# Two-layer hybrid diffusion transformer with attention and grouped mixture-of-experts blocks

A Trainium2 kernel in Tile, and a series of changes to it. Each change is traced through the code, then its result is given.

The kernel keeps the residual stream transposed in `xT` and streams the large weights through a 43-slot SBUF arena, in the order in which the host code appends blocks to `plan`. In `moe` the 32 experts are walked in 16 pairs: `gather` picks up to 64 tokens per expert with a one-hot matmul, `up`, `gate` and `down` run the expert, and `combine` multiplies the weighted result by the transposed one-hot matrix and adds it to `xT`. One pair's `combine` runs while the next pair is being computed, and an If at pair 5 handles experts with more than 64 tokens. Matmuls write PSUM banks of tags A, B, C and G, two buffers each; the vector and scalar engines evacuate them into rotating rows of tags p, x, t, q, s and e. Tile derives the semaphores from the order of the code, and the PE order is fixed by hand inside `tc.manual_schedule(engines=PE)`.

## The inputs

The reference program's inputs, by name, type and shape:

~~~text
x: float32 [1, 256, 1024]
c: float32 [1, 1024]
ctx: float32 [1, 256, 1024]
c_ctx: float32 [1024]
mod_w: float32 [2, 1024, 6144]
mod_b: float32 [2, 6144]
norm_g: float32 [2, 2, 1024]
final_g: float32 [1024]
win_w_qkv: float32 [1, 1024, 1536]
win_sink: float32 [1, 16]
win_w_o: float32 [1, 1024, 1024]
diff_w_qkv: float32 [1, 1024, 3072]
diff_lambda: float32 [1, 4, 64]
diff_subln_g: float32 [1, 128]
diff_w_o: float32 [1, 1024, 1024]
pool_w_group: float32 [0, 4, 256, 256]
pool_b_group: float32 [0, 1024]
pool_scale: float32 [0, 1024]
rwkv_mu: float32 [0, 2, 6, 1024]
rwkv_w_rkv: float32 [0, 3, 1024, 1024]
rwkv_w0: float32 [0, 2, 1024]
rwkv_w_a1: float32 [0, 2, 1024, 64]
rwkv_w_a2: float32 [0, 2, 64, 1024]
rwkv_a0: float32 [0, 2, 1024]
rwkv_a_a1: float32 [0, 2, 1024, 64]
rwkv_a_a2: float32 [0, 2, 64, 1024]
rwkv_g1: float32 [0, 1024, 128]
rwkv_g2: float32 [0, 128, 1024]
rwkv_k_k: float32 [0, 1024]
rwkv_k_a: float32 [0, 1024]
rwkv_r_k: float32 [0, 16, 64]
rwkv_ln_w: float32 [0, 1024]
rwkv_ln_b: float32 [0, 1024]
rwkv_w_o: float32 [0, 1024, 1024]
moe_wg: float32 [2, 1024, 4]
moe_bg: float32 [2, 4]
moe_we: float32 [2, 1024, 32]
moe_be: float32 [2, 32]
moe_w_up: float32 [2, 32, 1024, 1024]
moe_w_down: float32 [2, 32, 512, 1024]
~~~

## The kernel

This version passes the check below. Parts that the changes do not touch are left out, as marked.

~~~python
import itertools
import math
from functools import partial
from contextlib import ExitStack
import numpy as np
import concourse.bass as bass
import concourse.tile as tile
from concourse import mybir
from concourse.masks import make_identity
F32 = mybir.dt.float32
F32R = mybir.dt.float32r
BF = mybir.dt.bfloat16
I32 = mybir.dt.int32
U32 = mybir.dt.uint32
AF = mybir.ActivationFunctionType
OP = mybir.AluOpType
AX = mybir.AxisListType
PSUM = bass.MemoryType.PSUM
PE = {mybir.EngineType.PE}
FOUR = {mybir.EngineType.PE, mybir.EngineType.DVE, mybir.EngineType.Activation, mybir.EngineType.Pool}
D = 1024
KT = D // 128
SEQ = 256
CTX = 256
HD = 64
GRID_W = 64
ROPE_BASE = 10000.0
EPS = 1e-6
N_GROUPS = 4
PER_GROUP = 8
NE = N_GROUPS * PER_GROUP
FF = 512
CAP = 64
SLOTS = 43
ATT0 = 6
ATT1 = 4
LAG0 = 2
WHOLE = ((), (0, 1))
FILL1 = ((1, 1, 1, 0), (0, 1, 1, 0))
QM = (1, 3, 5, 7)
MODS = range(0, 24, 3)
LATE = (0,) * 4 + (4,) * 4 + (3,) * 4 + (1,) * 4 + (0,) * 8
IF_AT = 5
HOLD = 3
BIG = 1e30
RSQRT = float(0x5F3759DF)
def hybrid_dit(tc, a, out):
    with ExitStack() as ctx:
        _hybrid_dit(ctx, tc, a, out)
def _hybrid_dit(ctx, tc, a, out):
# ... lines 51 to 53 left out
    nc.alloc_sbuf_tensor("arena", [128, SLOTS * 1024], F32)
    places = [[nc.alloc_sbuf_tensor_at(f"slot{c}{i}", [128, 1024], dt, offset=base + 4096 * i).ap()
               for c, dt in (("f", F32), ("r", F32R))] for i in range(SLOTS)]
    const = ctx.enter_context(tc.tile_pool(name="const", bufs=1))
    pool = ctx.enter_context(tc.tile_pool(name="act", bufs=1))
    psum = ctx.enter_context(tc.tile_pool(name="psum", bufs=1, space=PSUM))
    uid = [0]
    def nm(s):
        uid[0] += 1
        return f"{s}_{uid[0]}"
    BANKS = {"A": 2, "B": 2, "C": 2, "G": 2}
    def bank(tag):
        return psum.tile([128, 512], F32, name=nm("ps"), tag=f"ps{tag}", bufs=BANKS[tag])
    ROWS = {"p": 1, "x": 2, "t": 2, "q": 2, "s": 2, "e": 4}
    turns = dict.fromkeys(ROWS, 0)
    extra = {tag: [] for tag in ROWS}
    def row(tag, shape=(128, 512), dt=F32):
        more = extra[tag]
        i = turns[tag] % (ROWS[tag] + len(more))
        turns[tag] += 1
        if i < ROWS[tag]:
            return pool.tile(list(shape), dt, name=nm("row"), tag=f"row{tag}", bufs=ROWS[tag])
        v = more[i - ROWS[tag]][:shape[0], :int(np.prod(shape[1:]))]
        if dt != F32:
            v = v.bitcast(dt)
        if len(shape) == 3:
            v = v.rearrange("p (a b) -> p a b", a=shape[1])
        return v
    def tiny(tag, shape, dt=F32, bufs=4):
        n = int(np.prod(shape[1:]))
        v = pool.tile([128, n], dt, name=nm("ty"), tag=f"ty{tag}", bufs=bufs)
# ... lines 85 to 87 left out
    def small(shape, dt=F32):
        n = int(np.prod(shape[1:]))
        n = 4 if n <= 4 else 32
        t = pool.tile([128, n], dt, name=nm("s"), tag=f"s{n}_{dt}", bufs=8 if dt == F32 else 2)
        v = t[:shape[0], :int(np.prod(shape[1:]))]
        if len(shape) == 3:
            v = v.rearrange("p (a b) -> p a b", a=shape[1])
        return v
    free = list(range(SLOTS))
    class Slot:
        def __init__(self, recent=False):
            assert free, "no slot left"
            self.s = free.pop(-1 if recent else 0)
        def f(self, *shape, which=0):
            v = places[self.s][which]
            if shape:
                names = "abcd"[:len(shape)]
                v = v.rearrange(f"p ({' '.join(names)}) -> p {' '.join(names)}", **dict(zip(names, shape)))
            return v
        def r(self, *shape):
            return self.f(*shape, which=1)
        def free(self):
            free.append(self.s)
            self.s = None
    class Ring:
        def __init__(self, n):
            self.slots = [Slot() for _ in range(n)]
            self.i = 0
        def __call__(self):
            s = self.slots[self.i % len(self.slots)]
            self.i += 1
            return s
        def free(self):
            for s in self.slots:
                s.free()
    class Extra:
        def __init__(self):
            self.slots = [Slot() for _ in range(3)]
            rows = [s.f(2, 512)[:, h] for s in self.slots for h in range(2)]
            for tag, v in zip("eettps", rows):
                extra[tag].append(v)
        def free(self):
            for s in self.slots:
                s.free()
            for v in extra.values():
                v.clear()
    rooms = [Extra()]
    plan = []
    class Stream:
        def __init__(self):
            self.ready = []
            self.pos = 0
        def ahead(self, n):
            while len(self.ready) < n and self.pos < len(plan):
                self.one()
        def one(self):
# ... lines 144 to 148 left out
            self.ready.append((s, v))
        def next(self):
            if not self.ready:
                self.one()
            return self.ready.pop(0)
    stream = Stream()
    def plan_mod(l, third, halves, k):
        w = a["mod_w"][l, k * 128:(k + 2) * 128]
        for h in halves:
            for q in range(2):
                c0 = third * 2048 + q * 1024 + h * 512
                plan.append((w[:, c0:c0 + 512].rearrange("(q p) n -> p q n", p=128), (2, 512)))
    def plan_cols(src, c0, ks=range(0, KT, 2)):
        for k in ks:
            plan.append((src[k * 128:(k + 2) * 128, c0:c0 + 512].rearrange("(q p) n -> p q n", p=128), (2, 512)))
    def plan_out(src):
        for n in range(4):
            for k in range(0, KT, 4):
                plan.append((src[k * 128:(k + 4) * 128, n * 256:(n + 1) * 256].rearrange("(q p) n -> p q n", p=128),
                             (4, 256)))
    def plan_experts(l):
        for p in range(NE // 2):
            for k in range(KT):
                for s in range(2):
                    plan.append((a["moe_w_up"][l, 2 * p + s, k * 128:(k + 1) * 128, :], (1024,)))
            for k in range(4):
                for s in range(2):
                    w = a["moe_w_down"][l, 2 * p + s]
                    if p + 1 < NE // 2:
                        plan.append((w[k * 128:(k + 1) * 128, :], (1024,)))
                    else:
                        plan.append((w[:, k * 256:(k + 1) * 256].rearrange("(q p) n -> p q n", p=128), (4, 256)))
    late_cols = [(c, h, k) for c in (3, 2, 4, 5) for h in range(2) for k in range(0, KT, 2)]
    def plan_late(n):
        for _ in range(n):
            c, h, k = late_cols.pop(0)
            c0 = c * 1024 + h * 512
            plan.append((a["mod_w"][1, k * 128:(k + 2) * 128, c0:c0 + 512].rearrange("(q p) n -> p q n", p=128),
                         (2, 512)))
    wq0, wq1 = a["win_w_qkv"][0], a["diff_w_qkv"][0]
    mod_steps = [(m // 3, m % 3, (0, 1), k) for m in range(1, 4) for k in range(0, KT, 2)]
    for d in range(4):
        for k in range(0, KT, 4):
# ... lines 192 to 195 left out
        plan_cols(wq0, 1024, (2 * d,))
    todo = list(mod_steps)
    for c in range(2):
        for k in range(4):
            plan_cols(wq0, 512 * c, (2 * k,))
            if 4 * c + k in QM:
                plan_mod(*todo.pop(0))
    while todo:
        plan_mod(*todo.pop(0))
    plan_out(a["win_w_o"][0])
    plan_experts(0)
    for i, c0 in enumerate((2048, 2560, 1024, 0, 1536, 512)):
        for j, k in enumerate(range(0, KT, 2)):
            plan_cols(wq1, c0, (k,))
            plan_late(LATE[4 * i + j])
    for k in range(KT):
        plan.append((a["diff_w_o"][0, k * 128:(k + 1) * 128, :], (1024,)))
    plan_experts(1)
    rows_a = row("s", (128, 128))
    rows_b = row("s", (25, 128))
    nc.scalar.dma_start(rows_b[8:16], a["c"].rearrange("o (k p) -> (o k) p", p=128))
    nc.scalar.dma_start(rows_b[16:24], a["c_ctx"].rearrange("(k p) -> k p", p=128))
# ... lines 218 to 220 left out
    for t in range(4):
        src = a["x"] if t < 2 else a["ctx"]
        xt = Slot()
        nc.sync.dma_start(xt.f(), src[0, (t % 2) * 128:(t % 2 + 1) * 128, :])
        x_nat.append(xt)
    nc.scalar.dma_start(rows_a[0:96], a["mod_b"].rearrange("l (k p) -> (l k) p", p=128))
# ... lines 227 to 251 left out
    sink_n = const.tile([128, 16], F32, name="sink_n")
    nc.sync.dma_start(sink_n, bass.AP(tensor=a["win_sink"].tensor, offset=a["win_sink"].offset,
                                      ap=[[0, 128], [1, 16]]))
    ident = const.tile([128, 128], F32, name="ident")
    make_identity(nc, ident)
    ident2 = const.tile([128, 64], F32, name="ident2")
    ve.tensor_tensor(ident2, ident[:, 0:64], ident[:, 64:128], op=OP.add)
    ones = const.tile([128, 128], F32, name="ones")
    ve.memset(ones, 1.0)
    ident_b = const.tile([128, 128], BF, name="ident_b")
    ve.tensor_copy(ident_b, ident)
    ones_b = const.tile([128, 128], BF, name="ones_b")
# ... lines 264 to 268 left out
    before_b = const.tile([128, 128], BF, name="before_b")
    ve.tensor_scalar(before_b, diff_f, 0.0, None, op0=OP.is_gt)
    mask_b = []
    for t, op in enumerate((OP.is_gt, OP.is_lt)):
        m = const.tile([128, 128], BF, name=f"mask_b{t}")
# ... lines 274 to 277 left out
    idx1 = const.tile([128, CAP], F32, name="idx1")
    ve.tensor_copy(idx1, idx_i)
    down4 = const.tile([128, 4], F32, name="down4")
    ve.tensor_scalar(down4, idx1[:, 0:4], -1.0, 5.0, op0=OP.mult, op1=OP.add)
    va = homes[0].v[:, 836:964]
    vb = const.tile([128, 25], F32, name="vb")
# ... lines 284 to 296 left out
    keep = const.tile([128, 48], F32, name="keep")
# ... lines 298 to 301 left out
    subln = const.tile([128, 1], F32, name="subln")
    lam_init = 0.8 - 0.6 * math.exp(-0.3)
    ve.tensor_scalar(subln, vb[:, 24:25], 1.0 - lam_init, None, op0=OP.mult)
    nsink = const.tile([128, 16], F32, name="nsink")
    ve.tensor_scalar(nsink, sink_n, -1.0, None, op0=OP.mult)
    nlam = const.tile([128, 1], F32, name="nlam")
    mods = [const.tile([128, 6, KT, 2], F32, name=f"mod{l}") for l in range(2)]
    scl = [[const.tile([128, KT, 2], F32, name=f"scl{l}_{n}") for n in range(2)] for l in range(2)]
    mod_acc = []
    def mod_step(tag="G"):
        l, third, halves, k = mod_steps.pop(0)
        if k == 0 and halves[0] == 0:
            mod_acc[:] = [bank(tag)]
        acc = mod_acc[0]
        ws = [(2 * h + q, stream.next()) for h in halves for q in range(2)]
        for kk in range(2):
            for j, w in ws:
                pe.matmul(acc[32 * j:32 * j + 32, :], cs[:, k + kk, :], w[1][:, kk, :],
                          start=(k + kk == 0), stop=(k + kk == KT - 1))
        for _, w in ws:
            w[0].free()
        if k + 2 == KT:
            h0, nh = halves[0], len(halves)
            hb = slice(64 * h0, 64 * (h0 + nh))
            return partial(mod_finish, l, third, halves, hb, acc)
    def mod_finish(l, third, halves, hb, acc):
        h0, nh = halves[0], len(halves)
        sb = row("q")
        ve.tensor_copy(sb[hb], acc[hb])
        tp = bank("G")
        for b in range(4):
            pe.transpose(tp[:, b * 64 * nh:(b + 1) * 64 * nh], sb[hb, b * 128:(b + 1) * 128], ident[hb, hb])
        tv = tp[:, 0:256 * nh].rearrange("p (b h q r) -> p h b q r", b=4, h=nh, q=2)
        for q in range(2):
            c = third * 2 + q
            k0 = l * 48 + c * 8
            for i, h in enumerate(halves):
                hs = slice(4 * h, 4 * h + 4)
                ve.tensor_tensor(mods[l][:, c, hs, :], tv[:, i, :, q, 0:2],
                                 va[:, k0 + 4 * h:k0 + 4 * h + 4].unsqueeze(2).to_broadcast([128, 4, 2]), op=OP.add)
            for n, chunk in ((0, 1), (1, 4)):
                if chunk == c:
                    g0 = 96 + (l * 2 + n) * 8
                    hs = slice(4 * h0, 4 * (h0 + nh))
                    ve.scalar_tensor_tensor(scl[l][n][:, hs], mods[l][:, c, hs], 1.0,
                                            va[:, g0 + 4 * h0:g0 + 4 * (h0 + nh)].unsqueeze(2)
                                            .to_broadcast([128, 4 * nh, 2]), op0=OP.add, op1=OP.mult)
    def mod_quarter(d):
# ... lines 350 to 357 left out
        return acc
    def mod_quarter_finish(d, acc):
        sb = row("q")
        ve.tensor_copy(sb[:, 0:256], acc[:, 0:256])
# ... lines 362 to 373 left out
    def mod_run(n):
        for _ in range(n):
            done = mod_step()
            if done:
                done()
    x_slots = [Slot(recent=True) for _ in range(KT // 2)]
    xT = [x_slots[k // 2].f(2, 512)[:, k % 2] for k in range(KT)]
    def rsqrt_of(ss, scale, n, dst):
# ... lines 382 to 385 left out
        for i in range(3):
# ... lines 387 to 389 left out
            ve.scalar_tensor_tensor(o, t, 1.5, y, op0=OP.add, op1=OP.mult)
    def spread(ri, n):
        dg = row("q")
        ps = bank("G")
        for r in reversed(range(n // 256)):
            for t in (2 * r, 2 * r + 1):
                ts = slice(t * 128, (t + 1) * 128)
                if t % 2:
                    se.activation(dg[:, ts], ident, AF.Copy, scale=ri[:, t:t + 1])
                else:
                    ve.tensor_scalar(dg[:, ts], ident, ri[:, t:t + 1], None, op0=OP.mult)
            rs = slice(r * 256, (r + 1) * 256)
            pe.matmul(ps[:, rs], ones, dg[:, rs], start=True, stop=True)
        return ps
    class Norm:
# ... lines 405 to 421 left out
        def take(self):
            parts, self.parts = self.parts, []
            return parts
        def sums(self, last=True, parts=None):
            nt = self.n // 128
            first = self.ps is None
            self.ps = self.ps or bank("G")
            parts = self.take() if parts is None else parts
            for i, s in enumerate(parts):
                for t in range(nt):
                    pe.matmul(self.ps[:, t:t + 1], s[:, t * 128:(t + 1) * 128], ones[:, 0:1],
                              start=(first and t == 0), stop=(last and i == len(parts) - 1 and t == nt - 1))
                first = False
        def rinv(self, ri):
            if self.parts:
                self.sums()
            nt = self.n // 128
            rsqrt_of(self.ps[:, :nt], 1.0 / D, nt, ri)
            return ri
    def gated_add(l, n, k, ps, ncol):
        g = mods[l][:, 3 * n + 2]
        for r in range(ncol // 256):
            sl = slice(r * 256, (r + 1) * 256)
            ve.scalar_tensor_tensor(xT[k][:, sl], ps[:, sl], g[:, k, r:r + 1], xT[k][:, sl],
                                    op0=OP.mult, op1=OP.add)
    split_i = [0]
    def split(s, v, shape, eng=None):
        hi, lo = Slot(), Slot()
        hv, lv = hi.r(*shape), lo.r(*shape)
        se.activation(hv, v, AF.Copy)
        def rest():
            split_i[0] += 1
            (eng or (ge if split_i[0] % 3 == 0 else ve)).tensor_tensor(lv, v, hv.bitcast(F32), op=OP.subtract)
            s.free()
# ... lines 456 to 459 left out
        def __init__(self, hT, tiles, ws=None, pre=None, banks="AB"):
            self.hT, self.tiles, self.ws, self.pre = hT, tiles, ws, pre
            self.ps = {t: bank(banks[i // 2]) for i, t in enumerate(tiles)}
            self.k = 0
            self.it = None
# ... lines 465 to 482 left out
        def steps(self, n):
            self.it = self.it or self.run()
            for _ in range(n * len(self.tiles)):
                next(self.it)
            return self.ps
    def proj(hT, tiles, ws=None):
        return Proj(hT, tiles, ws).steps(KT // 2)
    def rope(dst, ps, t, nh):
        n = nh * HD
        u, w = row("p"), row("x")
# ... lines 493 to 501 left out
        ge.tensor_tensor(dst, u[:, :n], w[:, :n], op=OP.add)
    def roped(ps, t, nh):
        o = row("t")
        n = nh * HD
# ... lines 506 to 510 left out
    def flip(srcs, c):
        ps = bank("G")
        for j, x in enumerate(srcs):
            pe.transpose(ps[:, j * 128:(j + 1) * 128], x[:, c:c + 128], ident)
        return ps[:, :len(srcs) * 128]
    lower, upper = slice(0, 64), slice(64, 128)
    def stack(dst, ps, half):
        hb, ob = (lower, upper) if half == 0 else (upper, lower)
        se.activation(dst[hb], ps[hb], AF.Copy)
        ve.tensor_tensor(dst[ob], ps[hb], dst[hb].bitcast(F32), op=OP.subtract)
# ... lines 521 to 526 left out
    ss0 = const.tile([128, 4], F32, name="ss0")
    ri0 = const.tile([128, 4], F32, name="ri0")
# ... lines 529 to 534 left out
    xr = [xs_[k // 2].f(2, 512)[:, k % 2] for k in range(KT)]
    def x_turned(ks):
        for k in ks:
            ps = bank("C")
            for t in range(4):
                pe.transpose(ps[:, t * 128:(t + 1) * 128], x_nat[t].f()[:, k * 128:(k + 1) * 128], ident)
            se.activation(xT[k], ps, AF.Copy)
    def x_scaled(ks):
        for k in ks:
            ve.tensor_tensor(xr[k], xT[k], rib, op=OP.mult)
    def first_h(ks):
        sh = mods[0][:, 0]
        res = []
# ... lines 548 to 564 left out
    def kv_split(eng):
        ws.append(split(*stream.next(), (2, 512), eng))
        ws[-1][2]()
# ... lines 568 to 680 left out
    def probs0(hp, t, st):
# ... lines 682 to 684 left out
        PT, PC = PT0[hp][:2], PT0[hp][2]
# ... lines 686 to 704 left out
    def out0(hp):
        PT, PC = PT0[hp][:2], PT0[hp][2]
# ... lines 707 to 740 left out
    def logit_bias(l, nr):
# ... lines 742 to 746 left out
        lb = const.tile([128, nr, 36], F32, name=f"lb{l}")
# ... lines 748 to 752 left out
        return lb
    def part(v, c0, nt, n):
        return v[:, c0:c0 + nt * n].rearrange("p (t n) -> p t n", t=nt)
    class Post:
        def __init__(self, l, nt, lb=None):
# ... lines 758 to 774 left out
            self.norm = Norm(self.T, 2 if nr == 2 else 4, ge, tags="s" if nr == 2 else "st")
            self.lT = bank("G")
            self.wslot = Slot()
            self.ws = self.wslot.f()[:, 0:nr * KT * 36].rearrange("p (r k n) -> p r k n", r=nr, k=KT)
            for r in range(nr):
                ve.tensor_tensor(self.ws[:, r], wr[l], scl[l][1][:, :, r:r + 1].to_broadcast([128, KT, 36]), op=OP.mult)
            homes[l].slot.free()
            self.slots = [[Slot() for _ in range(1 if t in WHOLE[l] else 2)] for t in range(nt)]
            self.tok = [[s.r() if len(g) > 1 else s.f() for s in g] for g in self.slots]
            self.xa, self.xs, self.banks, self.finals = {}, {}, {}, []
        def add(self, k):
            self.norm.add(k)
            self.scaled(k)
# ... lines 788 to 797 left out
        def logit(self, k):
# ... lines 799 to 802 left out
            else:
                b = 64 * (k % 2)
                pe.matmul(self.lT[b:b + 36, 0:256], self.ws[:, 0, k, :], xT[k][:, 0:256], start=(k < 2),
                          stop=(k > KT - 3))
        def flip(self, h, tags, ks=range(4)):
            for t in range(self.nt):
                if ks[0] == 0:
# ... lines 810 to 828 left out
        def logits(self):
            l, nt = self.l, self.nt
            ls = row("x")
            for b in range(2):
                copied = se.activation(ls[0:36, b * 256:(b + 1) * 256], self.lT[64 * b:64 * b + 36, 0:256], AF.Copy)
            self.ri = self.norm.rinv(const.tile([128, nt], F32, name=f"ri{l}", tag="ri"))
            if self.finals:
                with tc.issue_after(copied.ins):
                    for k in range(KT):
                        self.scaled(k)
            lps = bank("G")
            self.work = row("e")
            lg = part(self.work, 0, nt, 36)
            for t in range(nt):
                for b in range(3 - self.nr):
                    c0 = t * 128 + 256 * b
                    pe.matmul(lps[:, t * 36:(t + 1) * 36], ls[0:36, c0:c0 + 128], ident[0:36, 0:36], start=(b == 0),
                              stop=(b == 2 - self.nr))
            for f in self.finals:
                f()
            for t in range(nt):
                ve.scalar_tensor_tensor(lg[:, t, :], lps[:, t * 36:(t + 1) * 36], self.ri[:, t:t + 1],
                                        self.lb[:, t // 2, :], op0=OP.mult, op1=OP.add)
            self.wslot.free()
            return lg
        def shift(self, t, eng):
            if self.nr == 1:
                return
            if t == 2:
                self.rr = small([128, 2])
                ve.reciprocal(self.rr, self.ri[:, 2:4])
            for h in range(2):
                hs = slice(h * 512, (h + 1) * 512)
                raw, db, rr = self.slots[t][-1].f()[:, hs], self.db.f()[:, hs], self.rr[:, t - 2:t - 1]
                if eng is ge:
                    f = row("x")
                    se.activation(f, db, AF.Copy, scale=rr)
                    ge.tensor_tensor(raw, raw, f, op=OP.add)
                else:
                    ve.scalar_tensor_tensor(raw, db, rr, raw, op0=OP.mult, op1=OP.add)
                if len(self.tok[t]) > 1:
                    hi, lo = (v[:, hs] for v in self.tok[t])
                    se.activation(hi, raw, AF.Copy)
                    ve.tensor_tensor(lo, raw, hi.bitcast(F32), op=OP.subtract)
            if t == 3:
                self.db.free()
    def moe(l, nt, post, after, finish):
        T = nt * 128
        with tc.manual_schedule(engines=PE):
            lg = post.logits()
        post.shift(2, ge)
        lgg, le = lg[:, :, 0:4], lg[:, :, 4:36]
        gm, fi = small([128, nt]), small([128, nt])
        ve.tensor_reduce(gm, lgg, axis=AX.X, op=OP.max)
        first = small([128, nt, 4])
        ve.tensor_tensor(first, lgg, gm.unsqueeze(2).to_broadcast([128, nt, 4]), op=OP.is_equal)
        ve.tensor_tensor(first, first, down4[:, None, :].to_broadcast([128, nt, 4]), op=OP.mult)
        ve.tensor_reduce(fi, first, axis=AX.X, op=OP.max)
        pen = small([128, nt, 4])
        ve.tensor_tensor(pen, first, fi.unsqueeze(2).to_broadcast([128, nt, 4]), op=OP.is_equal)
        ve.tensor_scalar(pen, pen, BIG, -BIG, op0=OP.mult, op1=OP.add)
        lem = part(post.work, 144, nt, NE)
        ve.tensor_tensor(lem.rearrange("p t (g e) -> p t g e", g=4), le.rearrange("p t (g e) -> p t g e", g=4),
                         pen.unsqueeze(3).to_broadcast([128, nt, 4, 8]), op=OP.add)
        top, pos, posf = small([128, nt, 8]), small([128, nt, 8], U32), small([128, nt, 8])
        for t in range(nt):
# ... lines 895 to 903 left out
        Mb = const.tile([128, nt, NE], BF, name=f"Mb{l}", tag="Mb")
# ... lines 905 to 910 left out
        key = const.tile([128, nt, NE], F32, name=f"key{l}", tag="key")
# ... lines 912 to 915 left out
        WR = const.tile([128, nt, NE // 2, 3], F32, name=f"WR{l}", tag="WR")
        W = WR[:, :, :, 0:2]
        cmi = const.tile([128, 1], I32, name=f"cmi{l}", tag="cmi")
        def weights():
# ... lines 920 to 937 left out
            wide = [128, nt, NE // 2, 2]
            ve.tensor_tensor(W, pairs[0], w1.unsqueeze(2).unsqueeze(3).to_broadcast(wide), op=OP.mult)
            ve.tensor_tensor(pairs[2], pairs[1], w2.unsqueeze(2).unsqueeze(3).to_broadcast(wide), op=OP.mult)
            ve.tensor_tensor(W, W, pairs[2], op=OP.add)
            if not unit:
                ve.tensor_copy(WR[:, :, :, 2], post.ri.unsqueeze(2).to_broadcast([128, nt, NE // 2]))
        h_slots, tok, unit = post.slots, post.tok, post.nr == 1
        np_ = NE // 2
        prev = st = None
        for p in range(np_):
            u = [bank("A"), bank("A")]
            final = p + 1 == np_
            def ups():
                for k in range(KT):
                    up(st, u, k)
                    if p == 0 and k == 1:
                        st["half"]()
                    if p == 0 and k == 2:
                        spread_tokens(l, st, 1)
                        gather_weights(st["P"], WR, p, st, 2)
                    if prev and k >= HOLD * final:
                        combine(l, T, prev, k - HOLD * final)
            if p == IF_AT:
                with tc.manual_schedule(engines=PE):
                    ups()
                hs_ = [Slot() for _ in range(KT // 2)]
                stream.ahead(len(free) - 1)
                most = nc.values_load(cmi[0:1, 0:1], min_val=0, max_val=T)
                with tc.If(most > CAP):
                    overflow(l, nt, key, W, None if unit else post.ri, tok, [hs_[k // 2].f(2, 512)[:, k % 2] for k in range(KT)])
                for s in hs_:
                    s.free()
            with tc.manual_schedule(engines=PE):
                if p == 0:
                    st = gather(l, nt, 0, key, WR, tok, unit, weights, ri=post.ri)
                if p != IF_AT:
                    ups()
                if final:
                    acT = gate_last(u, [partial(combine, l, T, prev, k) for k in range(KT - HOLD, KT)])
                else:
                    ac = gate(u)
                    nxt = gather(l, nt, p + 1, key, WR, tok, unit, None, lambda: turned(ac))
                    y = down(nxt["acT"], partial(spread_tokens, l, nxt))
                    prev = {"parts": weigh(y, st["w"][:, 0:1]), "PT": st["PT"]}
                    st = nxt
        with tc.manual_schedule(engines=PE):
            for s in itertools.chain(*h_slots):
                s.free()
            last = []
            def finals(c):
                for k in (2 * c, 2 * c + 1):
                    combine(l, T, {"parts": {k // 4: parts[c]}, "PT": st["PT"]}, k, k % 2)
                    last.append(after(k))
                    if len(last) > 2:
                        last.pop(0)()
            parts = []
            for c in range(4):
                parts.append(down_last(acT, c, st["w"][:, 0:1]))
                if c:
                    finals(c - 1)
# ... lines 998 to 1001 left out
    def gather(l, nt, p, key, WR, tok, unit, early=None, between=None, ri=None):
        T = nt * 128
        P = row("p", (128, nt, 128), F32R)
        made = ve.tensor_tensor(P.rearrange("p t (e c) -> p t e c", c=CAP),
                                idx1[:, None, None, :].to_broadcast([128, nt, 2, CAP]),
                                key[:, :, 2 * p:2 * p + 2].unsqueeze(3).to_broadcast([128, nt, 2, CAP]),
                                op=OP.is_equal)
        st = {"x": [], "xt": [], "ins": made, "w": tiny("ws", [128, 2])}
        if early:
            with tc.issue_after(made.ins):
                early()
        if ri is not None:
            st["P"] = P
            if not unit:
                wps = bank("G")
                for t in range(nt):
                    pe.matmul(wps[:, 0:1], P[:, t, :].bitcast(F32), ri[:, t:t + 1], start=(t == 0), stop=(t == nt - 1))
                ve.tensor_copy(st["w"][:, 1:2], wps[:, 0:1])
        else:
            gather_weights(P, WR, p, st, 2 if unit else 3)
        def half(h):
            hs = slice(h * 512, (h + 1) * 512)
            g = bank("G")
            for t in range(nt):
                for i, v in enumerate(tok[t]):
                    pe.matmul(g, P[:, t, :] if len(tok[t]) > 1 else P[:, t, :].bitcast(F32), v[:, hs],
                              start=(t == 0 and i == 0), stop=(t == nt - 1 and i == len(tok[t]) - 1))
            x = row("x")
            if unit and h:
                ve.tensor_copy(x, g)
            elif unit:
                se.activation(x, g, AF.Copy)
            elif h:
                ve.tensor_scalar(x, g, st["w"][:, 1:2], None, op0=OP.mult)
            else:
                se.activation(x, g, AF.Copy, scale=st["w"][:, 1:2])
            st["x"].append(x)
        half(0)
        ps = bank("G")
        for t in range(nt):
            pe.transpose(ps[:, t * 128:(t + 1) * 128], P[:, t, :].bitcast(F32), ident)
        st["PT"] = row("q", dt=F32R)
        se.activation(st["PT"][:, :T], ps[:, :T], AF.Copy)
        if between:
            st["acT"] = between()
        if ri is not None:
            spread_tokens(l, st, 0)
            st["half"] = partial(half, 1)
        else:
            half(1)
        return st
    def gather_weights(P, WR, p, st, n):
        wps = bank("G")
        nt = P.shape[1]
        for t in range(nt):
            pe.matmul(wps[:, 0:n], P[:, t, :].bitcast(F32), WR[:, t, p, 0:n], start=(t == 0), stop=(t == nt - 1))
        for s in range(2):
            pb = slice(64 * s, 64 * s + 64)
            ve.tensor_copy(st["w"][pb, 0:1], wps[pb, s:s + 1])
        if n == 3:
            ve.tensor_copy(st["w"][:, 1:2], wps[:, 2:3])
    def spread_tokens(l, st, h):
        ps = bank("G")
        for k in range(4):
            pe.transpose(ps[:, k * 128:(k + 1) * 128], st["x"][h][:, k * 128:(k + 1) * 128], ident)
        o = row("t")
        ve.tensor_tensor(o.rearrange("p (k c) -> p k c", k=4), ps.rearrange("p (k c) -> p k c", k=4),
                         mods[l][:, 3, 4 * h:4 * h + 4, 0:1].to_broadcast([128, 4, 128]), op=OP.add)
        st["xt"].append(o)
    def up(st, u, k):
        w = [stream.next() for _ in range(2)]
        for h in range(2):
            for s in range(2):
                c0 = (k % 4) * 128 + 64 * s
                pe.matmul(u[h][64 * s:64 * s + 64, :], st["xt"][k // 4][:, c0:c0 + 64],
                          w[s][1][:, h * 512:(h + 1) * 512], start=(k == 0), stop=(k == KT - 1))
        for s in range(2):
            w[s][0].free()
    def gate(u):
        th, ac = row("s"), row("s")
        se.activation(th, u[0], AF.Tanh, scale=0.5)
        ve.scalar_tensor_tensor(ac, th, 1.0, u[0], op0=OP.add, op1=OP.mult)
        ve.scalar_tensor_tensor(ac, ac, 0.5, u[1], op0=OP.mult, op1=OP.mult)
        return ac
    def gate_last(u, between):
        th, ac, acT = row("s"), row("s"), row("x")
        halves = [slice(h * 256, (h + 1) * 256) for h in range(2)]
        for hs in halves:
            se.activation(th[:, hs], u[0][:, hs], AF.Tanh, scale=0.5)
        for hs in halves:
            ve.scalar_tensor_tensor(ac[:, hs], th[:, hs], 1.0, u[0][:, hs], op0=OP.add, op1=OP.mult)
            ve.scalar_tensor_tensor(ac[:, hs], ac[:, hs], 0.5, u[1][:, hs], op0=OP.mult, op1=OP.mult)
        for f in between:
            f()
        for h, hs in enumerate(halves):
            ps = bank("G")
            for k in range(2):
                pe.transpose(ps[:, k * 128:(k + 1) * 128], ac[:, hs][:, k * 128:(k + 1) * 128], ident)
            se.activation(acT[:, hs], ps[:, 0:256], AF.Copy)
        return acT
    def turned(ac):
        ps = bank("C")
        for k in range(4):
            pe.transpose(ps[:, k * 128:(k + 1) * 128], ac[:, k * 128:(k + 1) * 128], ident)
        acT = row("s")
        se.activation(acT, ps, AF.Copy)
        return acT
    def down(acT, spread=None):
        y = [bank("B"), bank("B")]
        for k in range(4):
            w = [stream.next() for _ in range(2)]
            for h in range(2):
                for s in range(2):
                    c0 = k * 128 + 64 * s
                    pe.matmul(y[h][64 * s:64 * s + 64, :], acT[:, c0:c0 + 64],
                              w[s][1][:, h * 512:(h + 1) * 512], start=(k == 0), stop=(k == 3))
            for s in range(2):
                w[s][0].free()
            if spread and k in (1, 2):
                spread(k - 1)
        return y
    def down_last(acT, c, wsl):
        w = [stream.next() for _ in range(2)]
        y = bank("B")
        for k in range(4):
            for s in range(2):
                c0 = k * 128 + 64 * s
                pe.matmul(y[64 * s:64 * s + 64, 0:256], acT[:, c0:c0 + 64], w[s][1][:, k, :],
                          start=(k == 0), stop=(k == 3))
        for s in range(2):
            w[s][0].free()
        yh, yl = row("e", dt=F32R), row("e", dt=F32R)
        se.activation(yh[:, 0:256], y[:, 0:256], AF.Copy, scale=wsl)
        ve.scalar_tensor_tensor(yl[:, 0:256], y[:, 0:256], wsl, yh[:, 0:256].bitcast(F32), op0=OP.mult, op1=OP.subtract)
        return yh, yl
    def weigh(y, wsl):
        parts = []
        for h in range(2):
            yh, yl = row("e", dt=F32R), row("e", dt=F32R)
            se.activation(yh, y[h], AF.Copy, scale=wsl)
            ve.scalar_tensor_tensor(yl, y[h], wsl, yh.bitcast(F32), op0=OP.mult, op1=OP.subtract)
            parts.append((yh, yl))
        return parts
    def combine(l, T, st, k, place=None):
        ps = bank("C")
        place = k % 4 if place is None else place
        ks = slice(place * 128, (place + 1) * 128)
        for i, part in enumerate(st["parts"][k // 4]):
            pe.matmul(ps[:, :T], part[:, ks], st["PT"][:, :T], start=(i == 0), stop=(i == 1))
        gated_add(l, 1, k, ps, T)
    def overflow(l, nt, key, W, ri, tok, hT):
        T = nt * 128
        for t in range(nt):
            for h in range(2):
                hs = slice(h * 512, (h + 1) * 512)
                if len(tok[t]) > 1:
                    f = row("x")
                    hi, lo = (v[:, hs].bitcast(F32) for v in tok[t])
                    ve.tensor_tensor(f, hi, lo, op=OP.add)
                else:
                    f = tok[t][0][:, hs]
                if ri is not None:
                    v, f = f, row("x")
                    ve.tensor_scalar(f, v, ri[:, t:t + 1], None, op0=OP.mult)
# ... lines 1166 to 1175 left out
        cnt = const.tile([128, 1], F32, name=f"cnt{l}", tag="cnt")
# ... lines 1177 to 1251 left out
    def after0(k):
        norm.add(k)
        return lambda: None
# ... lines 1255 to 1264 left out
    def start1():
        rooms.append(Extra())
        homes.append(Home(1, nc.sync))
        homes[1].router()
        with tc.issue_after(norm.sq.ins):
            ws = [split(*stream.next(), (2, 512), ge) for _ in range(4)]
        acc, *rest = norm.take()
        norm.sums(True, rest + [acc])
        ri = norm.rinv(const.tile([128, 4], F32, name="ri_m1"))
        rib = spread(ri, 512)
        ws[0][2]()
        h_made = []
        for k in range(KT):
            x, h, s = row("t"), row("x"), Slot()
            v = s.r(2, 512)
            lo_eng = ge if k in (2, 4) else ve
            for r0, nr in ((1, 1), (0, 1)) if k == 0 else ((0, 2),):
                sl = slice(r0 * 256, (r0 + nr) * 256)
                ve.tensor_tensor(x[:, sl], xT[k][:, sl], rib[:, sl], op=OP.mult)
                for r in range(r0, r0 + nr):
                    rs = slice(r * 256, (r + 1) * 256)
                    sc, b = scl[1][0][:, k, r:r + 1], mods[1][:, 0, k, r:r + 1]
                    if r:
                        h_made[:] = [se.activation(h[:, rs], x[:, rs], AF.Identity, bias=b, scale=sc)]
                    else:
                        ve.tensor_scalar(h[:, rs], x[:, rs], sc, b, op0=OP.mult, op1=OP.add)
                se.activation(v[:, 0, sl], h[:, sl], AF.Copy)
                lo_eng.tensor_tensor(v[:, 1, sl], h[:, sl], v[:, 0, sl].bitcast(F32), op=OP.subtract)
            hT.append((s, v))
            if k in (1, 3, 5):
                ws[(k + 1) // 2][2]()
        left = [20]
        def pre():
            while left[0] and len(ws) < 3:
                left[0] -= 1
                with tc.issue_after(h_made[0].ins):
                    s = split(*stream.next(), (2, 512), ge)
                s[2]()
                ws.append(s)
                late_mods(LATE[23 - left[0]])
        every = (2, 3, 0, 1)
        ps4 = Proj(hT, every, ws, pre).steps(4)
# ... lines 1307 to 1312 left out
        q0.steps(2)
        k_flip1(ktok, (0, 1))
        q0.steps(1)
        k_flip1(ktok, (2, 3))
        q0.steps(1)
        attention1(q_rope1(q0.ps), ws, pre)
    late_todo = [(c, h, k) for c in (3, 2, 4, 5) for h in range(2) for k in range(0, KT, 2)]
    late_acc, late_fin = [], []
    def late_sum():
        ps = bank("G")
        for j in range(4):
            pe.matmul(ps[32 * j:32 * j + 32, :], ones[:, 0:32], late_acc[j][2], start=True, stop=True)
        sb = row("q")
        se.activation(sb, ps, AF.Copy)
        done, late_acc[:4] = late_acc[:4], []
        late_fin.append(partial(late_finish, sb, done))
    def late_finish(sb, done):
        tp = bank("G")
        for b in range(4):
            pe.transpose(tp[:, b * 128:(b + 1) * 128], sb[:, b * 128:(b + 1) * 128], ident)
        tv = tp.rearrange("p (b j r) -> p j b r", b=4, j=4)
        for j in range(4):
# ... lines 1335 to 1341 left out
    def late_mods(n):
        while late_fin:
            late_fin.pop(0)()
        for _ in range(n):
            c, h, k = late_todo.pop(0)
            if k == 0:
                late_acc.append((c, h, row("e")))
            acc = late_acc[-1][2]
            s, w = stream.next()
            for kk in range(2):
                if k + kk == 0:
                    ve.tensor_scalar(acc, w[:, kk, :], keep[:, 0:1], None, op0=OP.mult)
                else:
                    ve.scalar_tensor_tensor(acc, w[:, kk, :], keep[:, k + kk:k + kk + 1], acc, op0=OP.mult, op1=OP.add)
            s.free()
            if k == 2 and len(late_acc) > 4:
                late_sum()
    def move_x(after):
        slots = [Slot() for _ in range(2)]
        with tc.issue_after(after.ins):
            for k in range(KT):
                v = slots[k // 4].f(4, 256)[:, k % 4]
                se.activation(v, xT[k][:, 0:256], AF.Copy)
                xT[k] = v
        for s in x_slots:
            s.free()
    def k_rope1(ps4):
        return {t: roped(ps4[t], t, 8) for t in (2, 3, 0, 1)}
    def k_flip1(ktok, bs=range(4)):
        for b in bs:
            ps = flip([ktok[t] for t in range(4)], b * 128)
            o = Slot()
            v = o.r(2, 512)
            for j in range(2):
                stack(v[:, j, :], ps, j)
            kT1.append((o, v))
    def q_rope1(ps2):
        return [roped(ps2[t], t, 8) for t in range(2)]
# ... lines 1380 to 1387 left out
    oT1, o_slots, yps, lb1, z0 = [], [], [], [], {}
    def score1(h, t, between):
        kt, qt = kT1[h][1], qT1[h][1]
        e = [row("e"), row("e")]
# ... lines 1392 to 1404 left out
    def mix1(z):
        c = tiny("ri", [128, 2])[:, 0:1]
        ve.reciprocal(c, z[1])
        ve.scalar_tensor_tensor(c, c, nlam, z[0], op0=OP.mult, op1=OP.mult)
        return c
    def mix2(e, c):
        ve.scalar_tensor_tensor(e[0], e[1], c, e[0], op0=OP.mult, op1=OP.add)
        return e[0]
    def turn1(at, AT, t):
        ps = bank("G")
        for k in range(4):
            pe.transpose(ps[:, k * 128:(k + 1) * 128], at[:, k * 128:(k + 1) * 128], ident)
        se.activation(AT[:, :, t * 128:(t + 1) * 128], ps.rearrange("p (k q) -> p k q", k=4), AF.Copy)
# ... lines 1418 to 1477 left out
        def fillers(n):
            for _ in range(n):
                next(it, None)
# ... lines 1481 to 1564 left out
    ri = norm.rinv(const.tile([128, 2], F32, name="ri_fin"))
# ... lines 1566 to 1571 left out
_INS = ["x", "c", "ctx", "c_ctx", "mod_w", "mod_b", "norm_g", "final_g", "win_w_qkv", "win_sink", "win_w_o",
        "diff_w_qkv", "diff_lambda", "diff_subln_g", "diff_w_o", "moe_wg", "moe_bg", "moe_we", "moe_be",
        "moe_w_up", "moe_w_down"]
_OUT = ((1, 256, 1024), "float32")
def _rope_tables():
# ... lines 1577 to 1579 left out
    col = np.tile(np.arange(GRID_W), rows).astype(f)
# ... lines 1581 to 1584 left out
    sign = np.tile(np.repeat(np.array([-1.0, 1.0], f), nf), 2)
    return np.cos(ang).astype(f), (np.sin(ang) * sign).astype(f)
def kernel(**inputs):
# ... lines 1588 to 1594 left out
    for n, v in arrays.items():
        feed[f"in_{n}"] = v
        aps[n] = nc.dram_tensor(f"in_{n}", v.shape, mybir.dt.from_np(v.dtype), kind="ExternalInput").ap()
    out = nc.dram_tensor("out_0", _OUT[0], mybir.dt.from_np(np.dtype(_OUT[1])), kind="ExternalOutput").ap()
# ... lines 1599 to 1603 left out
~~~

## The check

Each version is built for the chip and then run in the instruction-level simulator with its race detector on. The run must end, and the outputs must be finite and agree with the reference within bounds. A version can fail by a data race (a PSUM bank conflict among them), a semaphore race, a deadlock, NaN or inf, wrong values, a read of memory that it has not written, or a refusal by the build. The simulator fills memory that was never written with NaN and refuses most reads of bytes that still belong to an earlier tile. Tile gives a tile its slot at its first write; tiles of one tag take their slots in the order in which the code first writes them, while other ready work may be reordered; a deadlock over slots is found when the kernel is built.

## Change 1, to the kernel above

~~~diff
--- before.py
+++ after.py
@@ -1049,6 +1049,10 @@
             st["half"] = partial(half, 1)
         else:
             half(1)
+            if unit:
+                gather_weights(P, WR, p, st, 2)
+            for h in range(1 + unit):
+                spread_tokens(l, st, h)
         return st
     def gather_weights(P, WR, p, st, n):
         wps = bank("G")
~~~

The change adds, at the end of gather's later-pair branch, a gather_weights call when unit is true and one or two spread_tokens calls, leaving the existing calls in place. Two things are to be checked: whether st["xt"][0] and st["xt"][1] are the first and second halves when up reads them, and whether the row("t") buffers suffice for every tile spread_tokens appends.

With `unit` false, `range(1 + unit)` has one element, so a later pair's `gather` now appends the first half to `st["xt"]`. The pair loop still calls `down(nxt["acT"], partial(spread_tokens, l, nxt))`, and `spread(k - 1)` at k = 1 and k = 2 appends halves 0 and 1 to the same list. The list reads first, first, second. On the next trip `up` takes `st["xt"][k // 4]`, so for k = 4 to 7 it multiplies weight rows 512 to 1023 by token features 0 to 511. With `unit` true the list is 0, 1, 0, 1, and entries 0 and 1 are right.

`row("t")` turns over two pool tiles, and two more views while an `Extra` is held. A later pair appends three or four tiles, and `up` has read entries 0 and 1 before the next `gather` appends. A pool tile keeps its slot through its last read.

The buffers hold what was written; the index is wrong. Every pair after the first in the layer with `unit` false adds false expert outputs to `xT`.

Verdict: it gives wrong values.

Result: the version gave wrong values.

~~~text
output 0 (1, 256, 1024): relative error 1.167e+00 (under 2e-2 is asked for); farthest at (0, 183, 372): -57.39525604248047 for 29.608367919921875
~~~

## Change 2, to the kernel above

~~~diff
--- before.py
+++ after.py
@@ -41,7 +41,6 @@
 MODS = range(0, 24, 3)
 LATE = (0,) * 4 + (4,) * 4 + (3,) * 4 + (1,) * 4 + (0,) * 8
 IF_AT = 5
-HOLD = 3
 BIG = 1e30
 RSQRT = float(0x5F3759DF)
 def hybrid_dit(tc, a, out):
@@ -944,6 +943,8 @@
         h_slots, tok, unit = post.slots, post.tok, post.nr == 1
         np_ = NE // 2
         prev = st = None
+        early_ks = range(0, KT // 2) if T == 512 else ()
+        late_ks = range(len(early_ks), KT)
         for p in range(np_):
             u = [bank("A"), bank("A")]
             final = p + 1 == np_
@@ -952,14 +953,17 @@
                     up(st, u, k)
                     if p == 0 and k == 1:
                         st["half"]()
-                    if p == 0 and k == 2:
-                        spread_tokens(l, st, 1)
-                        gather_weights(st["P"], WR, p, st, 2)
-                    if prev and k >= HOLD * final:
-                        combine(l, T, prev, k - HOLD * final)
+                    if k == KT // 2 - 1:
+                        if len(st["xt"]) < 2:
+                            spread_tokens(l, st, 1)
+                        if p == 0:
+                            gather_weights(st["P"], WR, p, st, 2)
+                        if prev:
+                            combine(l, T, prev, early_ks)
             if p == IF_AT:
                 with tc.manual_schedule(engines=PE):
                     ups()
+                    combine(l, T, prev, late_ks)
                 hs_ = [Slot() for _ in range(KT // 2)]
                 stream.ahead(len(free) - 1)
                 most = nc.values_load(cmi[0:1, 0:1], min_val=0, max_val=T)
@@ -972,12 +976,14 @@
                     st = gather(l, nt, 0, key, WR, tok, unit, weights, ri=post.ri)
                 if p != IF_AT:
                     ups()
+                rest = partial(combine, l, T, prev, late_ks) if prev and p != IF_AT else lambda: None
                 if final:
-                    acT = gate_last(u, [partial(combine, l, T, prev, k) for k in range(KT - HOLD, KT)])
+                    acT = gate_last(u, rest)
                 else:
                     ac = gate(u)
+                    rest()
                     nxt = gather(l, nt, p + 1, key, WR, tok, unit, None, lambda: turned(ac))
-                    y = down(nxt["acT"], partial(spread_tokens, l, nxt))
+                    y = down(nxt["acT"])
                     prev = {"parts": weigh(y, st["w"][:, 0:1]), "PT": st["PT"]}
                     st = nxt
         with tc.manual_schedule(engines=PE):
@@ -986,7 +992,7 @@
             last = []
             def finals(c):
                 for k in (2 * c, 2 * c + 1):
-                    combine(l, T, {"parts": {k // 4: parts[c]}, "PT": st["PT"]}, k, k % 2)
+                    combine(l, T, {"parts": {k // 4: parts[c]}, "PT": st["PT"]}, (k,), k % 2)
                     last.append(after(k))
                     if len(last) > 2:
                         last.pop(0)()
@@ -1017,8 +1023,8 @@
                 for t in range(nt):
                     pe.matmul(wps[:, 0:1], P[:, t, :].bitcast(F32), ri[:, t:t + 1], start=(t == 0), stop=(t == nt - 1))
                 ve.tensor_copy(st["w"][:, 1:2], wps[:, 0:1])
-        else:
-            gather_weights(P, WR, p, st, 2 if unit else 3)
+        elif not unit:
+            gather_weights(P, WR, p, st, 3)
         def half(h):
             hs = slice(h * 512, (h + 1) * 512)
             g = bank("G")
@@ -1049,6 +1055,10 @@
             st["half"] = partial(half, 1)
         else:
             half(1)
+            if unit:
+                gather_weights(P, WR, p, st, 2)
+            for h in range(1 + unit):
+                spread_tokens(l, st, h)
         return st
     def gather_weights(P, WR, p, st, n):
         wps = bank("G")
@@ -1083,7 +1093,7 @@
         ve.scalar_tensor_tensor(ac, th, 1.0, u[0], op0=OP.add, op1=OP.mult)
         ve.scalar_tensor_tensor(ac, ac, 0.5, u[1], op0=OP.mult, op1=OP.mult)
         return ac
-    def gate_last(u, between):
+    def gate_last(u, rest):
         th, ac, acT = row("s"), row("s"), row("x")
         halves = [slice(h * 256, (h + 1) * 256) for h in range(2)]
         for hs in halves:
@@ -1091,8 +1101,7 @@
         for hs in halves:
             ve.scalar_tensor_tensor(ac[:, hs], th[:, hs], 1.0, u[0][:, hs], op0=OP.add, op1=OP.mult)
             ve.scalar_tensor_tensor(ac[:, hs], ac[:, hs], 0.5, u[1][:, hs], op0=OP.mult, op1=OP.mult)
-        for f in between:
-            f()
+        rest()
         for h, hs in enumerate(halves):
             ps = bank("G")
             for k in range(2):
@@ -1106,7 +1115,7 @@
         acT = row("s")
         se.activation(acT, ps, AF.Copy)
         return acT
-    def down(acT, spread=None):
+    def down(acT):
         y = [bank("B"), bank("B")]
         for k in range(4):
             w = [stream.next() for _ in range(2)]
@@ -1117,8 +1126,6 @@
                               w[s][1][:, h * 512:(h + 1) * 512], start=(k == 0), stop=(k == 3))
             for s in range(2):
                 w[s][0].free()
-            if spread and k in (1, 2):
-                spread(k - 1)
         return y
     def down_last(acT, c, wsl):
         w = [stream.next() for _ in range(2)]
@@ -1142,13 +1149,21 @@
             ve.scalar_tensor_tensor(yl, y[h], wsl, yh.bitcast(F32), op0=OP.mult, op1=OP.subtract)
             parts.append((yh, yl))
         return parts
-    def combine(l, T, st, k, place=None):
-        ps = bank("C")
-        place = k % 4 if place is None else place
-        ks = slice(place * 128, (place + 1) * 128)
-        for i, part in enumerate(st["parts"][k // 4]):
-            pe.matmul(ps[:, :T], part[:, ks], st["PT"][:, :T], start=(i == 0), stop=(i == 1))
-        gated_add(l, 1, k, ps, T)
+    def combine(l, T, st, ks, place=None):
+        per = 512 // T
+        adds = []
+        for n, k in enumerate(ks):
+            if n % per == 0:
+                ps = bank("CCBB"[n // per % 4])
+            c = k % 4 if place is None else place
+            out = ps[:, (n % per) * T:(n % per + 1) * T]
+            for i, part in enumerate(st["parts"][k // 4]):
+                pe.matmul(out, part[:, c * 128:(c + 1) * 128], st["PT"][:, :T], start=(i == 0), stop=(i == 1))
+            adds.append((k, out))
+            if (n + 1) % per == 0 or n + 1 == len(ks):
+                for kk, v in adds:
+                    gated_add(l, 1, kk, v, T)
+                adds = []
     def overflow(l, nt, key, W, ri, tok, hT):
         T = nt * 128
         for t in range(nt):
~~~

The change batches combine over banks of tags C and B, splits it into early_ks and late_ks, issues late_ks before the If at IF_AT, and moves spread_tokens and gather_weights. Two things are to be checked: whether every k of prev is added to xT exactly once for each p, and whether a second start=True in a shared bank leaves the first finished sum intact.

With T = 512, `early_ks` is 0 to 3 and `late_ks` 4 to 7; with T = 256 they are empty and 0 to 7. `prev` is set at the end of every pair but the last, so p = 1 to 15 consume it. `ups` runs the early call only at `k == KT // 2 - 1`, once per pair. The late call runs through `rest`, after `gate(u)` or inside `gate_last` at p = 15. At p = 5 it stands after `ups()`, ahead of the If, and `p != IF_AT` turns `rest` into an empty lambda. Each p from 1 to 15 adds the eight blocks of `prev`, each once.

With T = 512, `per` is 1 and every sum has its own bank. With T = 256 two sums take columns 0:256 and 256:512. Both matmuls of the first are traced before the second's `start=True`. The Trainium skill's page "PSUM — Partial Sum Buffer" says that such a start clears the bank's written bits and leaves its data. No later matmul adds to the first sum, so its cleared bits are never consulted. `gated_add` then reads both finished halves. The tag B banks are shared with `down`, but `weigh` reads each `y` before `combine` takes a bank, and `gated_add` reads each sum before the next `down`.

Verdict: it passes the check.

Result: the version passed the check.

## Change 3, on top of change 2

~~~diff
--- before.py
+++ after.py
@@ -39,7 +39,7 @@
 FILL1 = ((1, 1, 1, 0), (0, 1, 1, 0))
 QM = (1, 3, 5, 7)
 MODS = range(0, 24, 3)
-LATE = (0,) * 4 + (4,) * 4 + (3,) * 4 + (1,) * 4 + (0,) * 8
+LATE = (0,) * 4 + (2,) * 4 + (2,) * 4 + (0,) * 12
 IF_AT = 5
 BIG = 1e30
 RSQRT = float(0x5F3759DF)
@@ -177,7 +177,9 @@
                         plan.append((w[k * 128:(k + 1) * 128, :], (1024,)))
                     else:
                         plan.append((w[:, k * 256:(k + 1) * 256].rearrange("(q p) n -> p q n", p=128), (4, 256)))
-    late_cols = [(c, h, k) for c in (3, 2, 4, 5) for h in range(2) for k in range(0, KT, 2)]
+    late_first = [(c, h) for c in (3, 2) for h in range(2)]
+    late_cols = [(c, h, k) for k in range(0, KT, 2) for c, h in late_first]
+    late_cols += [(c, h, k) for c in (4, 5) for h in range(2) for k in range(0, KT, 2)]
     def plan_late(n):
         for _ in range(n):
             c, h, k = late_cols.pop(0)
@@ -207,6 +209,8 @@
         for j, k in enumerate(range(0, KT, 2)):
             plan_cols(wq1, c0, (k,))
             plan_late(LATE[4 * i + j])
+        if i == 0:
+            plan_late(16)
     for k in range(KT):
         plan.append((a["diff_w_o"][0, k * 128:(k + 1) * 128, :], (1024,)))
     plan_experts(1)
@@ -1115,7 +1119,7 @@
         acT = row("s")
         se.activation(acT, ps, AF.Copy)
         return acT
-    def down(acT):
+    def down(acT, spread=None):
         y = [bank("B"), bank("B")]
         for k in range(4):
             w = [stream.next() for _ in range(2)]
@@ -1126,6 +1130,8 @@
                               w[s][1][:, h * 512:(h + 1) * 512], start=(k == 0), stop=(k == 3))
             for s in range(2):
                 w[s][0].free()
+            if spread and k in (1, 2):
+                spread(k - 1)
         return y
     def down_last(acT, c, wsl):
         w = [stream.next() for _ in range(2)]
@@ -1286,6 +1292,7 @@
         acc, *rest = norm.take()
         norm.sums(True, rest + [acc])
         ri = norm.rinv(const.tile([128, 4], F32, name="ri_m1"))
+        summed = late_sums()
         rib = spread(ri, 512)
         ws[0][2]()
         h_made = []
@@ -1308,6 +1315,9 @@
             hT.append((s, v))
             if k in (1, 3, 5):
                 ws[(k + 1) // 2][2]()
+        sb = row("q")
+        se.activation(sb, summed, AF.Copy)
+        late_fin.append(partial(late_finish, sb, [(c, h, None) for c, h in late_first]))
         left = [20]
         def pre():
             while left[0] and len(ws) < 3:
@@ -1331,8 +1341,19 @@
         k_flip1(ktok, (2, 3))
         q0.steps(1)
         attention1(q_rope1(q0.ps), ws, pre)
-    late_todo = [(c, h, k) for c in (3, 2, 4, 5) for h in range(2) for k in range(0, KT, 2)]
+    late_todo = [(c, h, k) for c in (4, 5) for h in range(2) for k in range(0, KT, 2)]
     late_acc, late_fin = [], []
+    def late_sums():
+        ps = bank("C")
+        for k in range(0, KT, 2):
+            ws = [stream.next() for _ in late_first]
+            for kk in range(2):
+                for j, (_, w) in enumerate(ws):
+                    pe.matmul(ps[32 * j:32 * j + 32, :], keep[:, k + kk:k + kk + 1].to_broadcast([128, 32]), w[:, kk, :],
+                              start=(k + kk == 0), stop=(k + kk == KT - 1))
+            for s, _ in ws:
+                s.free()
+        return ps
     def late_sum():
         ps = bank("G")
         for j in range(4):
@@ -1369,8 +1390,6 @@
                 else:
                     ve.scalar_tensor_tensor(acc, w[:, kk, :], keep[:, k + kk:k + kk + 1], acc, op0=OP.mult, op1=OP.add)
             s.free()
-            if k == 2 and len(late_acc) > 4:
-                late_sum()
     def move_x(after):
         slots = [Slot() for _ in range(2)]
         with tc.issue_after(after.ins):
~~~

The change sums the first sixteen late modulation blocks by matmuls in a new late_sums, leaves sixteen to late_mods, and removes its late_sum call. Two things are to be checked: whether stream.next() gives late_sums and late_mods their blocks in the order planned from late_cols, and whether each 32-partition strip of ps keeps its own sum while the four groups interleave.

After the four blocks of `c0` = 2048, `plan_late(16)` appends blocks k by k, with (3,0), (3,1), (2,0), (2,1) inside each k. `start1` takes four blocks for `ws`, then `late_sums` takes four per k in the order of `late_first`, for k = 0, 2, 4, 6. The remaining plan puts two late blocks behind each of the next eight weight blocks. `pre` takes one block and calls `late_mods(LATE[23 - left[0]])`, indices 4 to 23, which gives 2 eight times. These 16 match `late_todo`, chunks 4 and 5. `late_acc` never exceeds four entries, so the deleted condition could not fire.

Strip j writes partitions 32j to 32j + 31 of one bank, from a [128, 32] stationary operand. The Trainium skill's page "PSUM — Partial Sum Buffer" states that a start clears bits over the bank in the quadrants written, and that groups in different quadrants are independent. Each strip is one quadrant, with one start at `k + kk == 0` and seven additions. Its operand `keep[:, k + kk:k + kk + 1]` is the column that `late_mods` uses, so every partition of the strip holds the full dot product.

Verdict: it passes the check.

Result: the version passed the check.
